# A change to a kernel

A Trainium2 kernel in raw Bass. Each change is traced through the code before it is run; then its result is given, and at the end why.

## The inputs

From the reference program:

~~~python
D_MODEL = 1024
BATCH = 1
SEQ = 512
DEPTH = 2
CHUNK = 64
HEAD_DIM = 64
ROT_DIM = HEAD_DIM // 4
ROPE_THETA = 500000.0
N_HEADS_A = 6
N_HEADS_B = 5
N_HEADS_C = 5
WIDTH_A = N_HEADS_A * HEAD_DIM
WIDTH_B = N_HEADS_B * HEAD_DIM
WIDTH_C = N_HEADS_C * HEAD_DIM
MIX_WIDTH = WIDTH_A + WIDTH_B + WIDTH_C
IDX_HEADS = 8
IDX_DIM = 64
TOPK_MAX = 256
PREV_CHUNKS = 8
BAND = (PREV_CHUNKS + 1) * CHUNK
REL_CLIP = 128
Q_BLOCK = 128
N_BRANCH = 3
FFN_HIDDEN = -(-8 * D_MODEL // (3 * 256)) * 256
RMS_EPS = 1e-6
FORGET_BIAS_LO = 2.0
FORGET_BIAS_HI = 6.0
SPLIT_SIZES = (WIDTH_A, WIDTH_A, WIDTH_A, IDX_HEADS * IDX_DIM, IDX_DIM, IDX_HEADS,
               3 * WIDTH_B, 3 * WIDTH_C, N_HEADS_C, N_BRANCH * D_MODEL)
IN_WIDTH = sum(SPLIT_SIZES)
CTX_LEN = 256
GRID_W = 64
POOL_WIDTH = 512
POOL_WINDOWS = (2, 4, 8, 16)
POOL_GROUPS = len(POOL_WINDOWS)
POOL_GC = POOL_WIDTH // POOL_GROUPS
N_HEADS = 4
V_DIM = 2 * HEAD_DIM
QK_WIDTH = N_HEADS * 2 * HEAD_DIM
ROPE_BASE = 10000.0
def setup_inputs(seed=0):
    out = dict(first_inputs(seed))
    for name, value in second_inputs(seed + 1).items():
        if name != "x":
            out[name + "_2"] = value
    return out
def setup_inputs(seed=0):
    import zlib
    import numpy as np
    out = dict(_drawn_inputs(seed))
    spreads = {}
    factors = {'ada_b': 3.679,
     'norm1_g': 4.099,
     'rel_bias': 3.373,
     'g_mix_2': 7.047,
     'g_mlp_2': 3.836,
     'lam_q2_2': 5.216,
     'g_subln_2': 8.0}
    for name, (base, spread) in spreads.items():
        noise = np.random.default_rng([zlib.crc32(name.encode()), seed]).standard_normal(out[name].shape)
        drawn = base * np.exp(spread * noise) if base else spread * noise
        out[name] = __import__('jax').numpy.asarray(drawn.astype(out[name].dtype))
    for name, factor in factors.items():
        out[name] = (out[name] * factor).astype(out[name].dtype)
    return out
~~~

## The kernel

This version passes the check below. Parts that the changes do not touch are left out, as marked.

~~~python
from contextlib import ExitStack
import numpy as np
import concourse.bass as bass
from concourse import mybir
from concourse.alu_op_type import AluOpType as ALU
F32 = mybir.dt.float32
F32R = mybir.dt.float32r
BF16 = mybir.dt.bfloat16
I32 = mybir.dt.int32
ACT = mybir.ActivationFunctionType
AX = mybir.AxisListType
P = 128
# ... lines 13 to 36 left out
TILE_OF = {("A", "q"): 0, ("A", "k"): 3, ("A", "v"): 6, ("B", "q"): 14, ("B", "k"): 16, ("B", "v"): 18,
# ... lines 38 to 46 left out
DEPTH = 2
# ... lines 48 to 54 left out
HEADS = {"A": HA, "B": HB, "C": HC}
HEAD_ORDER = {"A": tuple(range(HA)), "B": tuple(range(HB)), "C": (4, 0, 1, 2, 3)}
LAST_VALUES = {"A": ("A", 2), "B": ("B", 1), "C": ("C", 2)}
# ... lines 58 to 71 left out
    def at(self, *key):
        return self.sem, self.counts.get(key, self.step)
class Map:
    def __init__(self, nc, at):
        self.nc, self.at = nc, at
    def take(self, name, shape, dt=F32):
        size = int(np.prod(shape[1:])) * (2 if dt == BF16 else 4)
        t = self.nc.alloc_sbuf_tensor_at(name, shape, dt, offset=self.at)
        self.at += -(-size // 32) * 32
        return t
def ada_groups():
    def slots(layer, j0, j1):
        return [(layer + j // 24, j % 24) for j in range(j0, j1)]
    g = {"start": slots(0, 0, 8)}
    for l in range(DEPTH):
        g["norm1", l] = slots(l, 8, 10 if l else 8)
        g["rope", l] = slots(l, 10 if l else 8, 14)
        g["A", l] = slots(l, 14, 22)
        g["B", l] = slots(l, 22, 30)
# ... lines 91 to 105 stand in the diff
          2: (("p", 2), ("q", 3), ("k", 3), ("u", 1)), 3: (("u", 0), ("end", 0))}
FILL = {"index": [("A", "q", c) for c in range(3)],
        "top": [("A", which, c) for which in "vk" for c in range(3)] + [("B", "v", 0), ("B", "v", 1), ("B", "q", 0)],
        "A": [("B", "q", 1), ("B", "k", 0), ("B", "k", 1)],
        "B": ([("C", "v", c) for c in range(3)] + [("C", "q", 2), ("C", "k", 2), ("C", "q", 0), ("C", "q", 1), ("C", "k", 0),
                                                  ("C", "fcol", 0), ("C", "k", 1)]),
        "C": [("gate", "", g) for g in range(6)]}
FILL_BANKS = {"index": (7, 5, 6), "top": (0, 1, 2, 3), "A": (4, 5), "B": (4, 5), "C": (4, 5)}
FORGET_AT = {("v", 2): "absolute", ("q", 2): "log", ("k", 2): "sum", ("k", 1): "columns"}
ROPE_ORDER = (0, 3, 1, 4, 2, 5)
STEPS2 = {"q": KT, "k": KT + 4, "u": KT, "p": 1, "v": 3 * KT, "end": 16}
SPLIT2_AT = {0: 4, 1: 5, 2: 3, 3: 2, 6: 6, 7: 1, 10: 0}
OUT2_AT = {3: 4, 4: 5, 7: 3, 8: 2, 9: 6, 11: 1, 13: 0}
CENTRE_IN = {("q", 2): 3, ("v", 1): 2, ("u", 0): 1}
PART2 = {"u": 0, "q": 1, "k": 2}
OUT2_ORDER = (4, 5, 6, 3, 2, 1, 0, 7)
# ... lines 122 to 138 left out
def out_tile(kind, h):
    return 5 if h == 4 and kind != "A" else {"A": 0, "B": 3, "C": 6}[kind] + h // 2
def tile_kind(kind, t):
    return "C" if (kind, t) == ("B", 2) else kind
def pace(steps, total, slots):
    done = 0
    for i in range(slots):
        for _ in range(done, (i + 1) * total // slots):
            next(steps)
        done = (i + 1) * total // slots
        if i == slots - 1:
            for _ in steps:
# ... lines 151 to 154 left out
def slab_order(a):
    order = []
    def ada_slot(layer, j):
        order.append((("ada", layer, j), KT, 256,
                      [(slice(0, KT), slice(0, 256), P, rows_of(a["ada_w"][layer], 0, KT, j * 256, 256))]))
    def ada(group):
        for layer, j in ADA[group]:
            ada_slot(layer, j)
    def matrix(key, w, c0, cols, kt=KT, r0=0):
        order.append((key, kt, cols, [(slice(0, kt), slice(0, cols), P, rows_of(w, r0, kt, c0, cols))]))
    ada("start")
    for l in range(DEPTH):
# ... lines 167 to 169 left out
        def ada_some(group, j0, j1):
            for slot in ADA[group, l][j0:j1]:
                ada_slot(*slot)
        matrix((l, "qi", 0), wi, TQI * P, 256)
        matrix((l, "ki"), wi, TKI * P, P)
        ada(("norm1", l))
        matrix((l, "qi", 1), wi, TQI * P + 256, 256)
        part("A", "q", 0)
        part("A", "q", 1)
        part("A", "v", 0)
        part("A", "v", 1)
        ada_some("rope", 0, 1)
        part("A", "k", 0)
        ada_some("rope", 1, 3)
        part("A", "k", 1)
        ada_some("rope", 3, 4)
        part("B", "v", 0)
        ada_some("rope", 4, 6)
        part("B", "q", 0)
        part("B", "k", 0)
        ada_some("A", 0, 8)
        part("C", "v", 0)
        part("C", "v", 1)
        ada_some("B", 0, 2)
        part("C", "q", 1)
        part("C", "k", 1)
        ada_some("B", 2, 4)
        part("C", "q", 0)
        ada_some("B", 4, 6)
        part("C", "k", 0)
        ada_some("B", 6, 8)
# ... lines 201 to 210 left out
        for t0, nt in CHUNKS1:
            for t in range(t0, t0 + nt):
                order.append(((l, "ffn", t), KT, 256,
                              [(slice(0, KT), slice(0, P), P, rows_of(a["w_ffn_in"][l], 0, KT, t * P, P)),
                               (slice(0, KT), slice(P, 2 * P), P, rows_of(a["w_ffn_in"][l], 0, KT, t * P + FFN, P))]))
                if t == 1:
                    ada(("norm2", l))
                if l == DEPTH - 1 and 2 <= t < 2 + len(ADA["feed", l]):
                    ada_slot(*ADA["feed", l][t - 2])
            for i in range(4):
                matrix((l, "down", t0, i), a["w_ffn_out"][l], i * 256, 256, kt=nt, r0=t0 * P)
    for L in range(DEPTH):
        w = a["w_in_2"][L]
        def qk_slab(n):
            order.append(((L, "qk", n), KT, 256,
                          [(slice(0, KT), slice(0, P), P, rows_of(w, 0, KT, POOLW + n * P, P)),
# ... lines 227 to 232 stand in the diff
        matrix((L, "v2", 1), w, 3 * POOLW + 256, 256)
        qk_slab(3)
        matrix((L, "u", 0), w, 0, 256)
        for i in range(4):
            matrix((L, "out2", i), a["w_out_2"][L], i * 256, 256)
        for chunk in range(DFF // D):
            for i in range(5):
# ... lines 240 to 247 stand in the diff
                        ada_slot(*slot)
            for i in range(4):
                matrix((L, "down2", chunk, i), a["w_mlp2_2"][L], i * 256, 256, r0=chunk * D)
    return order
def program(nc, counts, a):
    tensor, vector, scalar, gpsimd, sync = nc.tensor, nc.vector, nc.scalar, nc.gpsimd, nc.sync
    scope = ExitStack()
    def signal(name, step=1):
        return Signal(nc, scope, name, counts, step)
    top = Map(nc, SBUF0)
    X = top.take("x", [P, KT, TA])
    raw = top.take("raw_weights", [P, RAW, SLOT])
    whi = top.take("weights_hi", [P, 2, SLOT], F32R)
    wlo = top.take("weights_lo", [P, 2, SLOT], F32R)
    cst = top.take("constants", [P, 6, P])
# ... lines 263 to 266 left out
    ada_bias = top.take("ada_bias", [P, 2 * DEPTH, 48])
# ... lines 268 to 346 left out
    psum = scope.enter_context(nc.psum_tensor("psum", [P, 8 * 512], F32))
    bank = [psum[:, 512 * n:512 * n + 512] for n in range(8)]
# ... lines 349 to 355 left out
    for n, (key, kt, cols, pieces) in enumerate(order):
        slab[key] = (n % RAW, n_split % 2, kt, cols)
        n_split += key[0] != "ada"
    arrived = [signal(f"weights_arrived{r}", 16) for r in range(RAW)]
    loaded = {n: signal(f"loaded_{n}", 16) for n in
              ("cond", "const", "causal", "ada_bias", "pos", "rope", "x", "ctx", "negsel", "cols", "diagonals", "g1",
# ... lines 362 to 365 left out
    ada_row, ada_col = signal("ada_row_done"), signal("ada_columns_done")
# ... lines 367 to 369 left out
    ada_moved, probs, probt_out, biased = (signal(n) for n in ("ada_row_out", "probabilities", "prob_t_out", "bias_made"))
    o_hi, hid_hi, act_misc = signal("o_rounded"), signal("hidden_rounded"), signal("act_aside")
    paired, inverted, scaled, h_lo = (signal(n) for n in ("squares_paired", "inverted", "scaled", "h_split"))
    mod_done, roped, indexed, found = (signal(n) for n in ("mod_done", "roped", "indexed", "found"))
# ... lines 374 to 379 left out
        at = 0 if work.shape[-1] == TA else TC
        return work[:, n, x0 - at:x1 - at]
    def queries(kind, t):
        return q_b[:, t, :] if kind == "B" and t < 2 else qk[:, t, :]
    def keys(kind, t):
        return k_b[:, t, :] if kind == "B" and t < 2 else qk[:, 3 + t, :]
    def values_of(kind, c):
        if kind == "B" and c < 2:
            return X[:, :, c * P:c * P + P].rearrange("p (n a) d -> p n a d", a=2)[:, :, 0, :]
        return val[:, :, c * P:c * P + P]
    def staged(kind, c):
        return staging_c[:, c % 2, :] if kind == "C" else soft[:, 3 + (c + 3 * (kind == "B")) % 2, :]
# ... lines 392 to 399 left out
    def sync_engine():
        for n, (key, kt, cols, pieces) in enumerate(order):
            r = n % RAW
            view = raw[:, r, 0:kt * cols].rearrange("p (k n) -> p k n", k=kt)
            if n >= RAW and order[n - RAW][0][0] == "ada":
# ... lines 405 to 415 left out
    def gpsimd_engine():
        used = [None, None]
        for n, (key, kt, cols, pieces) in enumerate(order):
            if key[0] == "ada":
# ... lines 420 to 432 left out
    def tensor_engine():
        free = [dve_misc.at("init")] * 8
        tensor.wait_ge(*loaded["const"].at())
        tensor.wait_ge(*loaded["negsel"].at())
        def ada_steps(name, l=None):
            rounds = ada_rounds(ADA[name if l is None else (name, l)])
            bk, cols = ADA_BANKS[name]
            if not rounds:
                return
            def columns(r):
                layer, j = rounds[r][-1]
                tensor.wait_ge(*ada_moved.at(layer, j))
                if r == 0:
                    tensor.wait_ge(*free[cols])
                for h in range(2):
                    at = 3 * ROUND * (2 * r + h)
                    ins = tensor.matmul(bank[cols][:, at:at + 3 * ROUND], ada_rows[:, r % 2, h * P:h * P + P],
                                        sel[:, 0:3 * ROUND], start=r == 0 and h == 0,
                                        stop=r == len(rounds) - 1 and h == 1, skip_group_check=True)
                ins.then_inc(*ada_col.up(layer, j))
                for slot in rounds[r]:
                    ada_col.note(*slot)
            for rnd, slots in enumerate(rounds):
                for c, (layer, j) in enumerate(slots):
                    r = slab["ada", layer, j][0]
                    view = raw[:, r, 0:KT * 256].rearrange("p (k n) -> p k n", k=KT)
                    tensor.wait_ge(*arrived[r].at("ada", layer, j))
                    if c == 0:
                        tensor.wait_ge(*free[bk])
                    at = 3 * (ROUND - 1 - c)
                    for kk in range(2):
                        for g in range(4):
                            ins = tensor.matmul(bank[bk][32 * g:32 * g + 32, 0:256], cond[:, 4 * kk + g, at:at + 32],
                                                view[:, 4 * kk + g, :], start=c == 0 and kk == 0,
                                                stop=c == len(slots) - 1 and kk == 1, tile_position=(0, 32 * g))
# ... lines 468 to 475 stand in the diff
        def finish(steps):
            for _ in steps:
                pass
        def product(out, stationary, moving, first, last, shared=False):
            (sh, sl), (mh, ml) = stationary, moving
            tensor.matmul(out, sh, mh, start=first, stop=False, skip_group_check=shared)
            tensor.matmul(out, sh, ml, start=False, stop=False, skip_group_check=shared)
            return tensor.matmul(out, sl, mh, start=False, stop=last, skip_group_check=shared)
        def split_slab(key):
            _, r, kt, cols = slab[key]
            tensor.wait_ge(*split.at(*key, 0))
            second_half[kt // 2] = split.at(*key, 1)
            return tuple(w[:, r, 0:kt * cols].rearrange("p (k n) -> p k n", k=kt) for w in (whi, wlo))
        pending, second_half = {}, {}
        def linear(key, w, c, h, cuts, banks, rows=None, k0=0):
# ... lines 491 to 504 left out
        def wide(keys, w, h, cuts, banks):
# ... lines 506 to 508 left out
            for k in range(KT):
# ... lines 510 to 513 left out
                places = iter(banks)
# ... lines 515 to 535 left out
            ins.then_inc(*meaned.up(which, l))
            free[6] = rooted.at(which, l)
        def spread_root(which, l, s, columns, n, ready):
            tensor.wait_ge(*ready)
            tensor.wait_ge(*free[7 - s])
            for j in range(n // P):
                ins = tensor.matmul(bank[7 - s][:, j * P:j * P + P], columns[:, j:j + 1].to_broadcast((P, P)), ident,
                                    start=True, stop=True)
            ins.then_inc(*spread.up(which, l, s))
        def spread_roots(segs, which, l):
            for s, (x0, x1, h0, m) in enumerate(segs):
                spread_root(which, l, s, roots[s], x1 - x0, inverted.at(which, l))
                free[7 - s] = scaled.at(which, l, s, KT - 1)
        def norm_parts(segs, which, l):
            for k in range(KT):
                pending[k] = [h_lo.at(which, l, s, k) for s in range(len(segs))]
# ... lines 552 to 558 stand in the diff
                spread_roots(segs, which, l)
                next(steps, None)
            held["modulation"] = steps
            if which != "final":
                norm_parts(segs, which, l)
        def enter(segs):
            out = [bank[7][:, 0:4], bank[7][:, 4:8]]
            spread_root("in1", 0, 1, roots[1], TC, inverted.at("ctx1", 0))
            free[6] = scaled.at("in1", 0, 1, KT - 1)
            tensor.wait_ge(*free[7])
            tensor.wait_ge(*paired.at("final1", None, 0, KT - 2))
            tile_sums(out[0], work1, 0, TC, TA, True, False)
            tensor.wait_ge(*paired.at("in1", 0, 0, KT - 2))
            tile_sums(out[1], work2, 0, TC, TA, False, False)
            tensor.wait_ge(*squared.at("final1", None, 0, KT - 1))
            tile_sums(out[0], work1, 1, TC, TA, False, False)
# ... lines 575 to 584 left out
        late, held = [], {}
        def tile1(l, kind, which, c, bk):
# ... lines 587 to 590 left out
            if first:
                held["slab"] = split_slab(slab_key)
            hi, lo = held["slab"]
# ... lines 594 to 631 left out
        def index(l):
# ... lines 633 to 638 left out
            finish(held["modulation"])
# ... lines 640 to 683 left out
        def top(l):
            steps = ada_steps("rope", l)
            turns = iter(ROPE_ORDER)
            for n, (kind, which, c, bk) in enumerate(fill_banks("top")):
                for k, _ in enumerate(tile1(l, kind, which, c, bk)):
                    if (kind, which, c) in (("B", "v", 1), ("B", "q", 0)) and k in (0, 3, 6):
                        t = next(turns)
                        swap(qk[:, t, :], T, 4 + t // 3, (l, "A", t), perm, moved.at(l, "A", "qk"[t // 3], t % 3))
                if n >= 2:
                    next(steps, None)
            finish(steps)
        def attend(l, kind):
            heads = HEADS[kind]
            units = [(h, i) for h in HEAD_ORDER[kind] for i in range(TT)]
            def scores(u):
                h, i = units[u]
                w, bk = (i + 1) * P, u % 2
                if i == 0:
                    tensor.wait_ge(*padded.at(l, kind, h))
                    tensor.wait_ge(*(roped.at(l, "A", 3 + h // 2) if kind == "A" else
# ... lines 704 to 713 left out
                if kind == "A":
# ... lines 715 to 718 left out
                elif kind == "B":
# ... lines 720 to 734 left out
            def values(u):
                (h, i), q = units[u], u % 2
                tensor.wait_ge(*probt_out.at(l, kind, u))
                if i == 0:
                    tensor.wait_ge(*free[3])
                    if (kind, h) == ("B", 4):
# ... lines 741 to 747 left out
            steps = ada_steps(kind, l) if kind != "C" else iter(())
            fill = pace(fill1(l, kind), fill_steps(kind), len(units) + 2)
            scores(0)
            for u in range(len(units) + 2):
# ... lines 752 to 761 left out
                if u % 5 in (1, 3):
                    next(steps, None)
            finish(steps)
# ... lines 765 to 803 left out
        def feed(l):
            trickle = ada_steps("feed", l) if l == DEPTH - 1 else iter(())
            for t0, nt in CHUNKS1:
                for t in range(t0, t0 + nt):
                    q = t % 2
                    w = split_slab((l, "ffn", t))
                    if t == 0:
                        wide([(l, "ffn", 0, 0), (l, "ffn", 0, 1)], w, (hh, hl), [[(0, T)]] * 2, [0, 1])
                        finish(held["modulation"])
# ... lines 813 to 819 left out
                if l == DEPTH - 1 and t0 == CHUNKS1[-1][0]:
# ... lines 821 to 823 left out
        def first_layer(l):
            norm([(TC, TA, 0, 0)], work1, "norm1", l)
# ... lines 826 to 831 left out
            norm([(TC, TA, 0, 0)], work_out, "norm2", l)
            feed(l)
        def attend2(L, last, segs, value_tile, swap2):
            units = units2(last)
            per = len(units) // NH2
            ring, held = 0, {}
# ... lines 838 to 919 left out
            def out_part(i, k):
                if k == OUT2_ORDER[0]:
                    held["out2", i] = split_slab((L, "out2", i))
# ... lines 923 to 926 left out
                hi, lo = held["out2", i]
# ... lines 928 to 941 left out
            def extra(n):
                nonlocal ring
                late = []
                for kind, m in TILES2[n]:
# ... lines 946 to 966 left out
                    else:
                        part = PART2[kind]
                        slab_key, c = ((L, "u", m // 2), m % 2) if kind == "u" else ((L, "qk", m), part - 1)
                        if kind == "q" or (kind, m % 2) == ("u", 1):
                            held[slab_key] = split_slab(slab_key)
                        hi, lo = held[slab_key]
# ... lines 973 to 1013 left out
        def second_layer(L):
            last = L == DEPTH - 1
# ... lines 1016 to 1022 left out
                                  (hi[:, k, :], lo[:, k, :]), k == 0, k == KT - 1)
                    if k == KT - 1:
                        ins.then_inc(*tile.up(L, "v2", half, n))
                        free[bk] = moved.at(L, "v2", half, n)
                    if k % 2:
                        yield
            def swap2(part, n, bk):
                swap((q_t, k_t)[part - 1][:, n, TC:TA], T, bk, (L, "2", part, n), perm2,
                     moved.at(L, "in2", part, n, "tok"))
                free[bk] = roped.at(L, "2", part, n)
            both = [(TC, TA, TC, 1), (0, TC, 0, 2)]
            if L:
                norm(both, work2, "in1", L)
            else:
                enter(both)
            segs = [TOK] if last else [CTX, TOK]
# ... lines 1039 to 1044 stand in the diff
            tensor.wait_ge(*loaded["axial"].at())
            free[0] = free[1] = moved.at(L, "in2", 1, 0)
            free[2] = free[3] = moved.at(L, "in2", 2, 0)
            w = split_slab((L, "v2", 0))
            for n in range(TA // P):
                for _ in value_tile(0, n, w, 4 + n % 2):
                    pass
                if n in (1, 3):
                    swap2(1 + n // 2, 0, 1 if n == 1 else 3)
            tile.note("slab", L, "v2", 0)
            attend2(L, last, segs, value_tile, swap2)
            outs = [(TC, TA, 1, TC)] if last else [(TC, TA, 1, TC), (0, TC, 2, 0)]
            residual(("out2",), L, (gh, gl), outs, {}, 2)
            norm([(TC, TA, TC, 1)] if last else [(TC, TA, TC, 1), (0, TC, 0, 2)], work2, "in2", L)
            for chunk in range(DFF // D):
                if chunk == 0:
                    trickle = ada_steps("gm", L)
                elif chunk == 1 and not last:
                    trickle = ada_steps("up2", L)
                for i in range(4):
                    w = split_slab((L, "up2", chunk, i))
# ... lines 1066 to 1071 stand in the diff
                        if (chunk, i) != (0, 0):
                            linear((L, "up2", chunk, n), w, c * P, (gh, gl), segs, banks)
                        if chunk or n >= 2:
                            next(trickle, None)
                        for s, bk in enumerate(banks):
                            free[bk] = hid_lo.at(L, "2", chunk, n, s)
                    tile.note("slab", L, "up2", chunk, i)
                if chunk in (0, DFF // D - 1):
                    finish(trickle)
                residual(("down2", chunk), L, (uh2, ul2), outs,
                         {n: [hid_lo.at(L, "2", chunk, n)] for n in range(KT)})
        tensor.wait_ge(*dve_misc.at("cond"))
        start = ada_steps("start")
        for _ in range(ROUND - 1):
            next(start)
        sums([(TC, TA, 0, 0)], work1, "norm1", 0)
        next(start)
        spread_roots([(TC, TA, 0, 0)], "norm1", 0)
        finish(start)
        for l in range(DEPTH):
            first_layer(l)
        for L in range(DEPTH):
# ... lines 1094 to 1102 left out
    def scalar_engine():
# ... lines 1104 to 1112 left out
        scalar.dma_start(small[:, 0, 0:2], a["rope_cols"]).then_inc(*loaded["rope"].up())
# ... lines 1114 to 1116 left out
        def ada_steps(name, l=None):
            bk, cols = ADA_BANKS[name]
            for r, slots in enumerate(ada_rounds(ADA[name if l is None else (name, l)])):
                for _ in slots:
                    yield
                scalar.wait_ge(*ada_row.at("ada", *slots[-1]))
                scalar.copy(ada_rows[:, r % 2, :], bank[bk][:, 0:256]).then_inc(*ada_moved.up(*slots[-1]))
                for slot in slots:
                    ada_moved.note(*slot)
            yield
        def finish(steps):
            for _ in steps:
                pass
# ... lines 1130 to 1136 left out
                                  ACT.Square, scale=scale).then_inc(*squared.up(which, l, s, k))
        def root(segs, which, l):
            n = sum(x1 - x0 for x0, x1, h0, m in segs) // P
            scalar.wait_ge(*meaned.at(which, l))
            scalar.activation(small[:, 9:11, :].rearrange("p a c -> p (a c)")[:, 0:n], bank[6][:, 256:256 + n], ACT.Sqrt,
                              bias=eps[:, 0:1]).then_inc(*rooted.up(which, l))
        def enter_root():
            scalar.wait_ge(*meaned.at("in1", 0))
            scalar.activation(root1, bank[7][:, 0:4], ACT.Sqrt, bias=eps[:, 0:1]).then_inc(*rooted.up("final1"))
            scalar.wait_ge(*dve_misc.at("mean2"))
            scalar.activation(root2, root2, ACT.Sqrt, bias=eps[:, 0:1]).then_inc(*rooted.up("in1", 0))
        def norm(segs, which, l, hi):
            if (which, l) == ("in1", 0):
                enter_root()
            elif (which, l) != ("norm1", 0):
# ... lines 1152 to 1158 stand in the diff
                    scalar.activation(hi[:, k, h0:h0 + x1 - x0], bank[4 + n % 2][:, 0:x1 - x0], ACT.Identity,
                                      bias=col[:, 1, k, m:m + 1]).then_inc(*h_hi.up(which, l, s, k))
                    n += 1
        def index(l):
            qi = [val[:].rearrange("p n c -> p (n c)")[:, T * n:T * n + T] for n in range(3)] + [frow[:, 0, :]]
            relu, ki = soft[:, 3:5, :], soft[:, 5, :]
            def move_query(n, bk):
                scalar.wait_ge(*tile.at(l, "qi", n))
                scalar.activation(qi[n], bank[bk][:, :], ACT.Identity,
                                  bias=bt[:, TQI + n:TQI + n + 1]).then_inc(*moved.up(l, "qi", n))
            scalar.wait_ge(*h_lo.at("norm1", l, 0, KT - 1))
            move_query(0, 0)
            move_query(1, 1)
            scalar.wait_ge(*tile.at(l, "ki"))
            scalar.activation(ki, bank[2][:, :], ACT.Identity, bias=bt[:, TKI:TKI + 1]).then_inc(*moved.up(l, "ki"))
            scalar.activation(z, bank[2][heads_c, :], ACT.Identity, bias=bt[heads_c, TKI:TKI + 1]).then_inc(*moved.up(l, "f"))
# ... lines 1175 to 1191 left out
        def move_tile1(l, kind, which, c, bk):
# ... lines 1193 to 1204 left out
            else:
                if (kind, c) == ("A", 0):
                    scalar.wait_ge(*indexed.at(l, HI * (TT - 1) - 1))
                elif kind == "B" and c < 2:
                    scalar.wait_ge(*turned.at(l, "A", "v", c + 1))
# ... lines 1210 to 1234 left out
        def top(l):
            steps = ada_steps("rope", l)
            fill = fill1(l, "top")
            for n in range(len(FILL["top"])):
                for k in range(KT):
                    next(fill)
                if n >= 2:
                    next(steps, None)
            finish(steps)
        def attend(l, kind):
            heads = HEADS[kind]
            units = [(h, i) for h in HEAD_ORDER[kind] for i in range(TT)]
            def bias(u):
                (h, i), q = units[u], u % 2
                w = (i + 1) * P
                if i == 0:
                    scalar.wait_ge(*aside.at(l, "nf", h))
                    if u == 0:
                        scalar.wait_ge(*dve_misc.at(l, "fcol"))
                        scalar.wait_ge(*maxed.at(l, "B", HB * TT - 1))
# ... lines 1255 to 1258 left out
            def exponential(u):
                w, q, bk = (units[u][1] + 1) * P, u % 2, u % 2
                nm, rs = stat[:, u % 4, 0:1], stat[:, u % 4, 1:2]
                src, scale = bank[bk][:, 0:w], 1.0 if kind == "A" else -1.0
# ... lines 1263 to 1279 left out
            def pad(n):
# ... lines 1281 to 1283 left out
                if kind == "A":
                    scalar.wait_ge(*zeroed.at(l))
                    scalar.wait_ge(*roped.at(l, "A", h // 2))
# ... lines 1287 to 1290 left out
                elif kind != "A":
# ... lines 1292 to 1295 left out
            steps = ada_steps(kind, l) if kind != "C" else iter(())
            fill = pace(fill1(l, kind), fill_steps(kind), len(units) + 2)
            pad(0)
            if kind == "A":
# ... lines 1300 to 1302 left out
            for u in range(len(units) + 2):
                if u + 1 < len(units):
                    if kind == "B" and units[u + 1][1] == 1 and units[u + 1][0] + 1 < heads:
# ... lines 1306 to 1317 left out
                if u % 5 in (1, 3):
                    next(steps, None)
            finish(steps)
# ... lines 1321 to 1344 left out
        def feed(l):
            trickle = ada_steps("feed", l) if l == DEPTH - 1 else iter(())
            for t0, nt in CHUNKS1:
                for t in range(t0, t0 + nt):
# ... lines 1349 to 1354 left out
                    else:
                        scalar.wait_ge(*h_lo.at("norm2", l, 0, KT - 1))
# ... lines 1357 to 1361 left out
                if l == DEPTH - 1 and t0 == CHUNKS1[1][0]:
# ... lines 1363 to 1366 left out
        def first_layer(l):
            seg = [(TC, TA, 0, 0)]
            norm(seg, "norm1", l, hh)
# ... lines 1370 to 1375 left out
            for n in range(KT):
                square(n, seg, work_out, "norm2", l, [summed.at(l, "out", n, 0)])
            norm(seg, "norm2", l, hh)
            if l < DEPTH - 1:
                scalar.wait_ge(*dve_misc.at("scales", "norm2", l, 0))
# ... lines 1381 to 1384 left out
            feed(l)
            if l == DEPTH - 1:
                scalar.wait_ge(*meaned.at("ctx1", 0))
                scalar.activation(roots[1], bank[6][:, 256:258], ACT.Sqrt, bias=eps[:, 0:1]).then_inc(*rooted.up("ctx1", 0))
            for n in range(KT):
                key = ("norm1", l + 1) if l < DEPTH - 1 else ("final1", None)
                square(n, seg, work1, *key, [summed.at(l, "down", CHUNKS1[-1][0], n, 0)])
                if l == DEPTH - 1:
                    square(n, seg, work2, "in1", 0, [summed.at(l, "down", CHUNKS1[-1][0], n, 0)])
        def layer_columns2(L):
            scalar.dma_start(pcol2[:], a["cols2"][L]).then_inc(*loaded["cols2"].up(L, 0))
            scalar.dma_start(lamr, a["lam"][L:L + 1].to_broadcast((P, 4, HD))).then_inc(*loaded["cols2"].up(L))
        def lambdas(L):
            scalar.wait_ge(*dve_misc.at(L, "lam"))
            scalar.activation(lams[:, 2:4], lams[:, 0:2], ACT.Exp).then_inc(*act_misc.up(L, "lam"))
        def second_layer(L):
            last = L == DEPTH - 1
            segs = [TOK] if last else [CTX, TOK]
# ... lines 1403 to 1411 stand in the diff
                for (c0, c1), (bk, at) in zip([CTX, TOK] if part == 2 else segs, places):
                    src = bank[bk][:, at:at + c1 - c0]
                    if part == 0:
                        o = PAD if c0 == 0 else 3 * PAD
                        ins = scalar.copy(u_t[:, n, o + c0:o + c1], src)
                    else:
                        ins = scalar.activation((q_t, k_t)[part - 1][:, n, c0:c1], src, ACT.Copy,
                                                scale=HD ** -0.5 if part == 1 else 1.0)
                ins.then_inc(*moved.up(L, "in2", part, n))
                moved.note(L, "in2", part, n, "tok")
            def move_segment(part, n, c0, c1, bk):
                seg, src = "tok" if c0 else "ctx", bank[bk][:, 0:c1 - c0]
                scalar.wait_ge(*tile.at(L, "in2", part, n, seg))
                if part == 0:
                    o = PAD if c0 == 0 else 3 * PAD
# ... lines 1427 to 1450 left out
            for chunk in range(DFF // D):
                if chunk == 0:
                    trickle = ada_steps("gm", L)
                elif chunk == 1 and not last:
                    trickle = ada_steps("up2", L)
                for n in range(KT):
                    if chunk or n >= 2:
                        next(trickle, None)
                    for s, (c0, c1) in enumerate(segs):
                        bk = n % 4 if last else 2 * (n % 3) + s
                        scalar.wait_ge(*tile.at(L, "up2", chunk, n))
                        if count >= 2:
                            scalar.wait_ge(*dve_misc.at(L, "square", count - 2))
                        scalar.activation(sq2[:, count % 2, 0:c1 - c0], bank[bk][:, 0:c1 - c0],
                                          ACT.Relu).then_inc(*moved.up(L, "relu2", chunk, n, s))
                        count += 1
                    for s, (c0, c1) in enumerate(segs):
                        bk = n % 4 if last else 2 * (n % 3) + s
                        scalar.wait_ge(*dve_misc.at(L, "square", count - len(segs) + s))
                        if chunk and not n and not s:
                            scalar.wait_ge(*tile.at(L, "down2", chunk - 1, KT - 1))
                        scalar.copy(uh2[:, n, c0:c1], bank[bk][:, 0:c1 - c0]).then_inc(*hid_hi.up(L, "2", chunk, n, s))
                if chunk in (0, DFF // D - 1):
                    finish(trickle)
# ... lines 1475 to 1609 left out
        for n in range(KT):
            square(n, [(TC, TA, 0, 0)], work1, "norm1", 0, [loaded["x"].at()])
        root([(TC, TA, 0, 0)], "norm1", 0)
        finish(ada_steps("start"))
        scalar.dma_start(gf1[:], a["final1_cols"]).then_inc(*loaded["g1"].up())
        for l in range(DEPTH):
# ... lines 1616 to 1619 left out
        for L in range(DEPTH):
            second_layer(L)
        root([(TC, TA, TC, 1)], "final", None)
    def vector_engine():
# ... lines 1624 to 1636 left out
        def ada_finish(name, l=None):
            rounds = ada_rounds(ADA[name if l is None else (name, l)])
            cols = ADA_BANKS[name][1]
            vector.wait_ge(*ada_col.at(*rounds[-1][-1]))
            for r, slots in enumerate(rounds):
                at, n = 0, len(slots)
                found_columns = bank[cols][:, 6 * ROUND * r:6 * ROUND * r + 6 * ROUND].rearrange(
                    "p (h c m) -> p c h m", h=2, m=3)
                while at < n:
                    (layer, j0), end = slots[at], at + 1
                    while end < n and slots[end] == (layer, j0 + end - at):
                        end += 1
                    j1 = j0 + end - at
                    for m in range(3):
                        ins = vector.tensor_tensor(
                            mod[:, 2 * j0:2 * j1, m].rearrange("p (c h) -> p c h", h=2), found_columns[:, at:end, :, m],
                            ada_bias[:, layer, 2 * j0:2 * j1].rearrange("p (c h) -> p c h", h=2), ALU.add)
                    ins.then_inc(*mod_done.up(name, l))
                    at = end
# ... lines 1656 to 1690 left out
        def norm(segs, which, l, hi, lo):
            if (which, l) == ("in1", 0):
                enter()
            elif (which, l) != ("norm1", 0):
                invert(segs, which, l)
            steps = [(k, s) for k in range(KT) for s in range(len(segs))]
            def scale(n):
                k, s = steps[n]
# ... lines 1699 to 1701 left out
                if n >= 2:
                    vector.wait_ge(*h_lo.at(which, l, steps[n - 2][1], steps[n - 2][0]))
# ... lines 1704 to 1706 left out
            def low(n):
                k, s = steps[n]
# ... lines 1709 to 1714 left out
            for n in range(len(steps) + 1):
                if n < len(steps):
# ... lines 1717 to 1719 left out
        def angles():
            vector.wait_ge(*loaded["rope"].at())
# ... lines 1722 to 1748 left out
        def rope(x, bk, key, ready):
# ... lines 1750 to 1766 left out
        def index(l):
# ... lines 1768 to 1771 left out
            for n in range(2):
                rope(qi[n], n, (l, "qi", n), moved.at(l, "qi", n))
            if ADA["norm1", l]:
                ada_finish("norm1", l)
# ... lines 1776 to 1787 left out
            rope(qi[2], 3, (l, "qi", 2), moved.at(l, "qi", 2))
            rope(qi[3], 2, (l, "qi", 3), moved.at(l, "qi", 3))
# ... lines 1790 to 1827 left out
        def top(l):
# ... lines 1829 to 1832 left out
            for t in ROPE_ORDER:
                rope(qk[:, t, :], 4 + t // 3, (l, "A", t), moved.at(l, "A", "qk"[t // 3], t % 3))
            ada_finish("rope", l)
# ... lines 1836 to 1860 left out
        def attend(l, kind):
# ... lines 1862 to 1872 left out
            def maximum(u):
# ... lines 1874 to 1877 left out
                if kind == "A":
                    ins = vector.tensor_reduce(nm, bank[bk][:, 0:w], AX.X, ALU.max, negate=True)
                else:
                    if kind == "B":
# ... lines 1882 to 1904 left out
            if kind == "B":
                prepare(0)
            for u in range(len(units) + 2):
                if u + 1 < len(units) and kind == "B" and units[u + 1][1] == 0:
# ... lines 1909 to 1916 left out
            if kind != "C":
                ada_finish(kind, l)
# ... lines 1919 to 1956 left out
        def feed(l):
            for t0, nt in CHUNKS1:
                for t in range(t0, t0 + nt):
# ... lines 1960 to 1971 left out
                    if t == 0:
                        ada_finish("norm2", l)
                then = []
                if t0 == CHUNKS1[1][0] and l == DEPTH - 1:
                    ada_finish("feed", l)
# ... lines 1977 to 1979 left out
                if t0 == CHUNKS1[-1][0]:
                    seg = [(TC, TA, 0, 0)]
                    if l < DEPTH - 1:
                        then = [(seg, work1, "norm1", l + 1)]
# ... lines 1984 to 1989 left out
        def norm1_scales(l):
            vector.wait_ge(*mod_done.at(*(("norm2", l - 1) if l else ("start", None))))
            norm_scales(pcol[:, 0:KT], 1, 0, 0, ("norm1", l))
# ... lines 1993 to 2000 left out
        def first_layer(l):
            seg = [(TC, TA, 0, 0)]
            vector.wait_ge(*dve_misc.at(l, "bq"))
            vector.wait_ge(*dve_misc.at("scales", "norm1", l, 0))
            norm(seg, "norm1", l, hh, hl)
# ... lines 2006 to 2010 left out
            vector.wait_ge(*mod_done.at("B", l))
            norm_scales(pcol[:, KT:2 * KT], 4, 3, 0, ("norm2", l))
            residual(("out",), l, 2, seg, [(seg, work_out, "norm2", l)])
            vector.wait_ge(*dve_misc.at("scales", "norm2", l, 0))
            norm(seg, "norm2", l, hh, hl)
            feed(l)
# ... lines 2017 to 2037 left out
            vector.tensor_scalar(lams[:, 5:6], lams[:, 4:5], lam0, -1.0, ALU.add, ALU.mult)
            vector.tensor_scalar(lams[:, 6:7], pcol2[:, 2 * KT + 4:2 * KT + 5], 1.0 - lam0, None,
                                 ALU.mult).then_inc(*dve_misc.up(L, "lam_columns"))
        def second_scales(L):
            vector.wait_ge(*mod_done.at(*(("up2", L - 1) if L else ("norm2", DEPTH - 1))))
            for m in (1, 2):
                norm_scales(pcol2[:, 0:KT], 1, 0, m, ("in1", L))
            if L == 0:
                vector.wait_ge(*dve_misc.at("scales", "in1", 0, 2))
                vector.wait_ge(*loaded["g1"].at())
                vector.tensor_tensor(col[:, 0, :, 1], col[:, 0, :, 1], gf1[:], ALU.mult).then_inc(*dve_misc.up("scales_g1"))
        def second_layer(L):
            last = L == DEPTH - 1
            segs = [TOK] if last else [CTX, TOK]
            both = [(TC, TA, TC, 1), (0, TC, 0, 2)]
            vector.wait_ge(*dve_misc.at("scales", "in1", L, 2) if L else dve_misc.at("scales_g1"))
# ... lines 2054 to 2066 stand in the diff
            vector.wait_ge(*dve_misc.at("scales", "in2", L, 2))
            norm(both[:1] if last else both, "in2", L, gh, gl)
            if not last:
                lambdas(L + 1)
            count = 0
            for chunk in range(DFF // D):
                for n in range(KT):
                    for s, (c0, c1) in enumerate(segs):
                        x = bank[n % 4 if last else 2 * (n % 3) + s][:, 0:c1 - c0]
                        vector.wait_ge(*moved.at(L, "relu2", chunk, n, s))
                        vector.tensor_tensor(x, x, sq2[:, count % 2, 0:c1 - c0],
                                             ALU.mult).then_inc(*dve_misc.up(L, "square", count))
                        count += 1
                    for s, (c0, c1) in enumerate(segs):
                        x = bank[n % 4 if last else 2 * (n % 3) + s][:, 0:c1 - c0]
                        vector.wait_ge(*hid_hi.at(L, "2", chunk, n, s))
                        vector.wait_ge(*dve_misc.at(L, "square", count - len(segs) + s))
# ... lines 2084 to 2089 stand in the diff
                    vector.wait_ge(*mod_done.at("gm", L))
                if chunk == DFF // D - 1:
                    then = [(outs, work2, "final", None) if last else (outs, work2, "in1", L + 1)]
                    if not last:
                        ada_finish("up2", L)
                        second_scales(L + 1)
                residual(("down2", chunk), L, 5, outs, then)
        def centred_mean(L, g, segs):
            s_a, s_b = window[:, 0, :], window[:, 1, :]
            win, u = WINDOWS[g], u_t[:, g, :]
            vector.wait_ge(*moved.at(L, "in2", 0, g))
            vector.wait_ge(*dve_misc.at(L, "zero"))
            if g < 3:
                vector.wait_ge(*dve_misc.at(L, "centred", g + 1))
            vector.tensor_tensor(s_a[:, 1:UPAD], u[:, 0:UPAD - 1], u[:, 1:UPAD],
                                 ALU.add).then_inc(*dve_misc.up(L, "window", g, 1))
# ... lines 2106 to 2131 left out
        def attend2(L, last, segs):
# ... lines 2133 to 2172 left out
            def extra(n):
                nonlocal ring
                late, chain = [], iter(())
# ... lines 2176 to 2236 left out
        for n in range(KT):
            add_square(n, [(TC, TA, 0, 0)], work1, "norm1", 0)
        invert([(TC, TA, 0, 0)], "norm1", 0)
        vector.wait_ge(*loaded["ada_bias"].at())
        ada_finish("start")
        norm1_scales(0)
        vector.wait_ge(*dve_misc.at("sines"))
        for l in range(DEPTH):
            first_layer(l)
        vector.wait_ge(*loaded["axial"].at())
        for L in range(DEPTH):
# ... lines 2248 to 2353 left out
~~~

## The check

Each version is built for the chip and then run in the instruction-level simulator with its race detector on. The run must end, and the outputs must be finite and agree with the reference within bounds. A version can fail by a data race, a semaphore race, a deadlock, NaN or inf, wrong values, a read of memory that it has not written, or a refusal by the build. The simulator fills memory that was never written with NaN and refuses most reads of bytes that still belong to an earlier tile.

## Change 1, to the kernel above

~~~diff
--- before.py
+++ after.py
@@ -91,15 +91,17 @@
         g["norm2", l] = slots(l, 30, 32)
     for L in range(DEPTH):
         n = DEPTH + L
-        g["gm", L] = slots(n, 20, 24)
+        g["in2", L] = slots(n, 20, 22)
+        g["gm", L] = slots(n, 22, 24)
         if L < DEPTH - 1:
-            g["up2", L] = slots(n, 24, 44)
+            g["up2", L] = slots(n, 24, 42)
+            g["in1", L + 1] = slots(n, 42, 44)
     g["feed", DEPTH - 1] = slots(DEPTH, 8, 20)
     return g
 def ada_rounds(group):
     return [group[at:at + ROUND] for at in range(0, len(group), ROUND)]
 ADA = ada_groups()
-ADA_BANKS = {"start": (0, 2), "norm1": (3, 6), "norm2": (3, 6), "rope": (6, 7), "A": (6, 7), "B": (6, 7), "feed": (6, 7),
+ADA_BANKS = {"start": (0, 2), "norm1": (3, 6), "norm2": (3, 6), "in1": (3, 6), "in2": (3, 6), "rope": (6, 7), "A": (6, 7), "B": (6, 7), "feed": (6, 7),
              "gm": (6, 7), "up2": (6, 7)}
 ROUND = 8
 TILES2 = {0: (("q", 1), ("k", 1), ("u", 3), ("u", 2)), 1: (("q", 2), ("k", 2), ("v", 1), ("p", 3)),
@@ -227,6 +229,8 @@
                            (slice(0, KT), slice(P, 2 * P), P, rows_of(w, 0, KT, 2 * POOLW + n * P, P))]))
         qk_slab(0)
         matrix((L, "v2", 0), w, 3 * POOLW, 256)
+        if L:
+            ada(("in1", L))
         qk_slab(1)
         matrix((L, "u", 1), w, 256, 256)
         qk_slab(2)
@@ -240,8 +244,7 @@
                 if i < 4:
                     matrix((L, "up2", chunk, i), a["w_mlp1_2"][L], chunk * D + i * 256, 256)
                 if not chunk and 1 <= i <= 2:
-                    for slot in ADA["gm", L][2 * i - 2:2 * i]:
-                        ada_slot(*slot)
+                    ada(("in2", L) if i == 1 else ("gm", L))
                 if i and chunk and L < DEPTH - 1:
                     at = 8 * (chunk - 1) + 2 * (i - 1)
                     for slot in ADA["up2", L][at:at + 2]:
@@ -468,8 +471,9 @@
                     ins.then_inc(*ada_row.up("ada", layer, j))
                     if c == 0 and rnd:
                         columns(rnd - 1)
+                    if c == len(slots) - 1:
+                        free[bk] = ada_moved.at(*slots[-1])
                     yield
-                free[bk] = ada_moved.at(*slots[-1])
             columns(len(rounds) - 1)
             yield
             free[cols] = mod_done.at(name, l)
@@ -552,7 +556,7 @@
             u = [(k, s) for k in range(KT) for s in range(len(segs))]
             free[4], free[5] = h_lo.at(which, l, u[-2][1], u[-2][0]), h_lo.at(which, l, u[-1][1], u[-1][0])
         def norm(segs, work, which, l):
-            steps = ada_steps(which, l) if which in ("norm1", "norm2") else iter(())
+            steps = ada_steps(which, l) if (which, l) in ADA else iter(())
             if (which, l) != ("norm1", 0):
                 sums(segs, work, which, l)
                 next(steps, None)
@@ -1039,6 +1043,7 @@
             w = split_slab((L, "qk", 0))
             wide([(L, "in2", 1, 0), (L, "in2", 2, 0)], w, (gh, gl), [segs, [CTX, TOK]], [1, 2, 3] if last else [0, 1, 2, 3])
             tile.note("slab", L, "qk", 0)
+            finish(held["modulation"] if L else iter(()))
             if not L:
                 spread_root("tokens", None, 0, root1, T, scaled.at("in1", 0, 0, KT - 1))
                 free[7] = dve_misc.at("tokens", KT - 1)
@@ -1066,6 +1071,7 @@
                     if (chunk, i) == (0, 0):
                         wide([(L, "up2", 0, 0), (L, "up2", 0, 1)], w, (gh, gl), [segs] * 2,
                              [0, 1] if last else [0, 1, 2, 3])
+                        finish(held["modulation"])
                     for c in range(2):
                         n = 2 * i + c
                         banks = [n % 4] if last else [2 * (n % 3), 2 * (n % 3) + 1]
@@ -1152,7 +1158,7 @@
                 root(segs, which, l)
             n = 0
             for k in range(KT):
-                if k == 1 and which in ("norm1", "norm2"):
+                if k == 1 and (which, l) in ADA:
                     finish(ada_steps(which, l))
                 for s, (x0, x1, h0, m) in enumerate(segs):
                     scalar.wait_ge(*scaled.at(which, l, s, k))
@@ -1403,9 +1409,8 @@
             both = [(TC, TA, TC, 1), (0, TC, 0, 2)]
             outs = both[:1] if last else both
             norm(both, "in1", L, gh)
-            last_group = ADA["up2", L - 1] if L else ADA["feed", DEPTH - 1]
+            last_group = ADA["in1", L] if L else ADA["feed", DEPTH - 1]
             scalar.wait_ge(*ada_col.at(*last_group[-1]))
-            scalar.wait_ge(*ada_col.at(*last_group[-2]))
             scalar.dma_start(w_pool, a["w_pool_2"][L].rearrange("g c d -> c g d")).then_inc(*loaded["pool"].up(L))
             def move_tile(part, n, places):
                 scalar.wait_ge(*tile.at(L, "in2", part, n))
@@ -2054,13 +2059,15 @@
             norm(both, "in1", L, gh, gl)
             if L == 0:
                 leave()
+            if L:
+                ada_finish("in1", L)
             vector.wait_ge(*h_lo.at("in1", L, 1, KT - 1))
             vector.memset(u_t[:], 0.0).then_inc(*dve_misc.up(L, "zero"))
             rope2(L, 1, 0, 1)
             rope2(L, 2, 0, 3)
             attend2(L, last, segs)
             outs = [(TC, TA, 1, TC)] if last else [(TC, TA, 1, TC), (0, TC, 2, 0)]
-            vector.wait_ge(*mod_done.at(*(("up2", L - 1) if L else ("feed", DEPTH - 1))))
+            vector.wait_ge(*mod_done.at(*(("in1", L) if L else ("feed", DEPTH - 1))))
             for m in (1, 2):
                 norm_scales(pcol2[:, KT:2 * KT], 4, 3, m, ("in2", L))
             residual(("out2",), L, 2, outs, [(outs, work2, "in2", L)])
@@ -2084,6 +2091,8 @@
                         vector.tensor_tensor(ul2[:, n, c0:c1], x, uh2[:, n, c0:c1].bitcast(F32),
                                              ALU.subtract).then_inc(*hid_lo.up(L, "2", chunk, n, s))
                     hid_lo.note(L, "2", chunk, n)
+                    if not chunk and not n:
+                        ada_finish("in2", L)
                 then = []
                 if chunk == 0:
                     ada_finish("gm", L)
~~~

### Trace

**Step 1. Hunks in order.**
- `ada_groups`: "gm" shrinks to slots 22–23 and a new "in2" takes 20–21. "up2" (L=0) runs 24..41, and new ("in1", 1) is `slots(2, 42, 44)` = (3,18),(3,19).
- `ADA_BANKS`: in1 and in2 use row bank 3 and column bank 6.
- `slab_order`: in1 slabs follow qk 0 and v2 0. In chunk 0, in2 slabs follow up2 i=1 and gm slabs follow i=2.
- Tensor `ada_steps`: `free[bk]` is set before the last slot's yield.
- Tensor `norm`: the generator is chosen by `(which, l) in ADA`. `finish(held["modulation"])` is added after both wide calls.
- Scalar `norm`: same membership test. The w_pool wait now names ("in1", L), and the wait on `[-2]` is gone.
- Vector: `ada_finish("in1", L)`, a changed `mod_done` wait, and `ada_finish("in2", L)` after chunk 0, n=0.

**Step 2. Slot coverage.** One slot is two mod columns. Before, gm held 20..23; now 20,21 + 22,23. up2 before: (3,0)..(3,19); now (3,0)..(3,17) plus in1 18,19. Is every slot issued? The up2 slab slice is `at = 8 * (chunk - 1) + 2 * (i - 1)`: the last non-empty pair is at=16 (slots 16,17), and at=18 yields nothing. in1 issues its own two. Every slot occurs once in the order, and the layer index 3 fits `ada_bias` [P, 4, 48].

**Step 3. Who reads mod, and when?** `second_scales(1)` uses parts 0 and 1, columns 0..15, slots 0..7: in up2. The out2 gate, part 2, is slots 8..11: in up2. `norm_scales(..., 4, 3, m, ("in2", L))` reads columns 24..39, and 36..39 now come from in1. The wait there became `mod_done.at(*(("in1", L) if L else ("feed", DEPTH - 1)))`, and the vector stream runs `ada_finish("in1", L)` earlier. For L=0 feed still brings slots 8..19 of layer 2. The down2 gate, part 5, columns 40..47, needs in2 and gm; the wait on `mod_done.at("gm", L)` is a later count of the same DVE semaphore, so it covers in2. No column is read early.

**Step 4. Membership test.** Keys that match are norm1 0/1, norm2 0/1, in1 1, in2 0/1. ("in1", 0) and ("final", None) do not match. ("norm1", 0) is an empty group as before: tensor returns at `if not rounds`, scalar yields once.

**Step 5. Generator pacing for two slots.** In tensor `norm("in1", 1)`: the first `next` issues slot 18 into bank 3 after `free[3]`; `spread_roots` follows; the second `next` issues slot 19. It now stops at the yield with `free[3] = ada_moved.at(3, 19)` already set. Would wide, banks [1, 2, 3], overwrite unread rows otherwise? With the assignment after the yield it could; the moved line gives it the right condition. The body of wide that waits on free is left out. Scalar copies at `k == 1`, waiting on `ada_row` of slot 19, which tensor issued before wide and which needs no scalar output later than the root. No cycle.

**Step 6. Bank 6.** It carries sums, then for s=1 the spread root, with `free[6] = scaled.at(which, l, 1, KT - 1)`. `columns(0)` runs only in the finish after wide and waits on `free[6]` and `ada_moved`. DVE finishes all of `norm` before `ada_finish("in1", L)`, so the scaled value arrives. For the last in2 there is one segment, so `free[6]` is the rooted signal and the root has been read. Columns occupy 0..47 with a start on the first matmul; nothing accumulates there at that time. After finish, `free[6] = mod_done.at(name, l)`.

**Step 7. Does gm after in2 hang?** gm's row bank is 6. Tensor at n=2 waits on mod_done in2. DVE issues it after n=0, whose inputs come from wide; its `ada_col` comes from the finish directly after wide. Both precede n=2's trickle. gm then: n=2 slot 22, n=3 slot 23, n=4 columns. Scalar yields at 2 and 3 and copies at n=4 before the relu of tile 4; tensor has issued slot 23 by then. It advances.

**Step 8. up2 pacing.** Rounds are 8, 8, 2. Chunk 1 takes 0..7, chunk 2 takes 8..15, chunk 3 takes 16, 17 at n=0, 1, and columns come at n=2 while scalar copies r=2 at its n=2. The highest column is 24·5+24=144, inside 512. The earlier `free[6]` assignment at a round's end names a copy scalar performs at its next step; up2 tiles use banks 0..5 only (`2 * (n % 3) + s`), so none of them blocks on it.

**Step 9. Slab ring.** Tensor consumes in1 slabs before qk 0, though they arrive after qk 0 and v2 0. Could sync stall? Non-ada raw slots are emptied by the GpSimd split. The two splits take the two hi/lo buffers of down2 i=2 and i=3, whose matmuls come before this norm. So in1 arrives. For in2: up2 0 and 1 reuse the out2 2 and 3 buffers, also consumed. For gm at n=2: the load of slab up2 2 must be issued first, and it waits for the split of up2 1. RAW and the sync wait lines are partly left out, but each predecessor in the ring is either split or consumed by `ada_row` at this point.

**Step 10. `ada_rows` reuse.** in2 r=0 and gm r=0 share slot 0. Scalar's gm copy waits for gm's `ada_row`, issued after in2's columns matmuls. The Trainium skill's TensorE page states that matmuls start and complete in program order, so that increment implies the reads are over. The same holds for up2 r=2 then in1 r=0. Should w_pool lie on that memory, its DMA waits on `ada_col.at(*last_group[-1])`, in1's columns, the last in order. The dropped `[-2]` is in the same two-slot round (feed: same four-slot round), and each round notes one count, so nothing is lost.

**Step 11. Scalar's w_pool wait as a cycle.** Scalar stops after `norm(both, "in1", L, gh)` until columns. Tensor reaches them needing only wide (h parts complete, banks free), `ada_moved` and scaled; no tile move comes between. DVE's wait on the same signal is likewise after its norm. For L=0 `iter(())` is finished and the feed wait stands.

**Step 12. Bank 3 before the new row matmuls.** The residual's settings of `free[3]` are left out. Both row uses follow sums over squares of the finished residual, and each stays on the tensor queue under `wait_ge(*free[bk])`. Bank 3 is next used by wide (L=0 in2; L=1 in1) or by n=3 (last in2), behind `ada_moved`. The scalar copy reads bank 3 with `ada_row` of the last slot waited on, so no earlier PE write overlaps it there.

**Step 13. Weighing.** No fault follows from the printed lines. The riskiest new access is wide's write to bank 3 right after the in1 or in2 rows. It is closed by `if c == len(slots) - 1: free[bk] = ada_moved.at(*slots[-1])` before the yield, provided wide waits on `free`. Remaining doubt sits in the unseen residual, wide and memory-map lines. The forecast is that the version passes.

Verdict before the run: it passes the check (chance of passing: 86 in 100).

### Result

The version passed the check. It also gave the right result on a Trainium2 chip.

## Why change 1 passed

A near version failed with a data race:

~~~text
PsumBankConflict: PSUM bank conflict (core 0): PE WRITE(psum) and the earlier Activation READ(psum) both use PSUM bank 3, partitions 0-31, and nothing orders them: the earlier instruction is Activation instruction #999 and engine PE is only synchronized with Activation instructions through #998.
Prior Instruction I-23974 : ACT TensorCopy wait:S[ada_row_done]>=70 out=[dt.float32@ada_rows_58_set:[[512, 128], [1, 256]]] in=[dt.float32@psum_set+1536:[[4096, 128], [1, 256]]]  update:S[ada_row_out]++1
[cut]
~~~

From that version to this one:

~~~diff
--- before.py
+++ after.py
@@ -472,6 +472,7 @@
                     if c == 0 and rnd:
                         columns(rnd - 1)
+                    if c == len(slots) - 1:
+                        free[bk] = ada_moved.at(*slots[-1])
                     yield
-                free[bk] = ada_moved.at(*slots[-1])
             columns(len(rounds) - 1)
             yield
~~~

The easiest place to break is bank 3 between the last row product of a two-slot group and `wide`. In `norm`, the second `next(steps, None)` issues the last slot and stops at `yield`. `wide` then writes banks `[0, 1, 2, 3]` (in2, L=0) or `[1, 2, 3]` (in1, L=1), and only afterwards does `finish(held["modulation"])` resume the generator. With the assignment before the `yield`, `free[3]` already names the ScalarE copy when `wide` runs.

The near version set it after the `yield`, so `free[3]` was stale. Its message shows a PE write to bank 3 against the Activation copy that waits for `ada_row_done` >= 70, with PE synchronized only through #998 and the copy at #999. Slots counted up to there: 8 start + 24 + 24 for the two first layers + 12 feed = 68, and in2 of L=0 brings 70. The blamed read is therefore the in2 copy. The writer is likely that `wide`, since the message gives no PE instruction id.

The deciding rule is in the message: a PE write and an Activation read of one PSUM bank and partitions must be ordered. The Trainium skill's PSUM page says such an overlap raises `PSUM_COLLISION` on trn2.

The trace in hindsight. The forecast was right. Steps 5 and 12 decided it: they place the moved assignment before `wide` and name its two exposed uses, in2 at L=0 and in1 at L=1. Step 5 and the closing step rested on the unprinted body of `wide` waiting on `free`. The two runs settle that at least for the copy the message blames, because moving that assignment alone removes the conflict. Step 9 rested on partly unprinted ring code, and step 12 on the unprinted residual. The pass shows no deadlock or race there in the simulator, and the chip run gave the right result.

To carry over. When a generator's work is split so that another routine writes PSUM while it is paused, check that the bank's release condition is recorded before the pausing `yield`, not after it.
